# A change to a kernel

A Trainium2 kernel in Tile for eight cores. Each change is traced through the code before it is run; then its result is given, and at the end why.

## The inputs

From the reference program:

~~~python
D_MODEL = 2048
BATCH = 1
SEQ = 256
DEPTH = 2
GRID_W = 64
POOL_WINDOWS = (2, 4, 8, 16)
POOL_GROUPS = 4
POOL_GROUP_W = D_MODEL // 16
POOL_W = POOL_GROUPS * POOL_GROUP_W
ATT_HEAD_DIM = 128
ATT_HEADS = (D_MODEL - POOL_W) // ATT_HEAD_DIM
ATT_KV_HEADS = 4
ATT_GROUP = ATT_HEADS // ATT_KV_HEADS
Q_W = ATT_HEADS * ATT_HEAD_DIM
KV_W = ATT_KV_HEADS * ATT_HEAD_DIM
Q_BLOCK = 128
ROPE_THETA = 10000.0
AB_IN_W = POOL_W + Q_W + 2 * KV_W
AB_OUT_W = POOL_W + Q_W
MLSTM_HEADS = 8
MLSTM_HEAD_DIM = D_MODEL // MLSTM_HEADS
MLSTM_W = MLSTM_HEADS * MLSTM_HEAD_DIM
MLSTM_CHUNK = 64
C_IN_W = 4 * MLSTM_W + 4 * MLSTM_HEADS
FORGET_BIAS = 3.0
D_FF = 5632
CONV_WIDTH = 3
NORM_EPS = 1e-6
kernel_name = "hybrid_pool_gqa_mlstm_convffn_encoder"
_drawn_inputs = setup_float32
def setup_float32(seed: int = 0) -> dict:
    key = jax.random.key(0)
    ks = jax.random.split(key, 20)
    n_even = (DEPTH + 1) // 2
    n_odd = DEPTH // 2
    f32 = jnp.float32
    def dense(k, shape, fan_in):
        return jax.random.normal(k, shape, f32) * (fan_in ** -0.5)
    def gain(k, shape):
        return 1.0 + 0.02 * jax.random.normal(k, shape, f32)
    x = jax.random.normal(ks[0], (BATCH, SEQ, D_MODEL), f32)
    norm_mix = gain(ks[1], (DEPTH, D_MODEL))
    norm_ffn = gain(ks[2], (DEPTH, D_MODEL))
    w_in_ab = dense(ks[3], (n_even, D_MODEL, AB_IN_W), D_MODEL)
    pool_w = dense(ks[4], (n_even, POOL_GROUPS, POOL_GROUP_W, POOL_GROUP_W), POOL_GROUP_W)
    pool_scale = gain(ks[5], (n_even, POOL_W))
    q_norm = gain(ks[6], (n_even, ATT_HEAD_DIM))
    k_norm = gain(ks[7], (n_even, ATT_HEAD_DIM))
    w_out_ab = dense(ks[8], (n_even, AB_OUT_W, D_MODEL), AB_OUT_W)
    w_in_c = dense(ks[9], (n_odd, D_MODEL, C_IN_W), D_MODEL)
    gate_base = jnp.array([0.0, FORGET_BIAS, 0.0, FORGET_BIAS], f32)[None, :, None]
    b_gate_c = (gate_base + 0.1 * jax.random.normal(ks[10], (n_odd, 4, MLSTM_HEADS), f32)).reshape(
        n_odd, 4 * MLSTM_HEADS
    )
    h_norm_c = gain(ks[11], (n_odd, MLSTM_W))
    w_out_c = dense(ks[12], (n_odd, MLSTM_W, D_MODEL), MLSTM_W)
    w_up = dense(ks[13], (DEPTH, D_MODEL, 2 * D_FF), D_MODEL)
    conv_w = dense(ks[14], (DEPTH, CONV_WIDTH, 2 * D_FF), CONV_WIDTH)
    conv_b = 0.02 * jax.random.normal(ks[15], (DEPTH, 2 * D_FF), f32)
    w_down = dense(ks[16], (DEPTH, D_FF, D_MODEL), D_FF)
    return {
        "x": x,
        "norm_mix": norm_mix,
        "norm_ffn": norm_ffn,
        "w_in_ab": w_in_ab,
        "pool_w": pool_w,
        "pool_scale": pool_scale,
        "q_norm": q_norm,
        "k_norm": k_norm,
        "w_out_ab": w_out_ab,
        "w_in_c": w_in_c,
        "b_gate_c": b_gate_c,
        "h_norm_c": h_norm_c,
        "w_out_c": w_out_c,
        "w_up": w_up,
        "conv_w": conv_w,
        "conv_b": conv_b,
        "w_down": w_down,
    }
def setup_float32(seed=0):
    import zlib
    import numpy as np
    out = dict(_drawn_inputs(seed))
    spreads = {}
    factors = {'pool_scale': 4.151,
     'q_norm': 8.0,
     'k_norm': 8.0,
     'h_norm_c': 23.05,
     'norm_ffn': 3.138,
     'conv_b': 3.208}
    for name, (base, spread) in spreads.items():
        noise = np.random.default_rng([zlib.crc32(name.encode()), seed]).standard_normal(out[name].shape)
        drawn = base * np.exp(spread * noise) if base else spread * noise
        out[name] = jnp.asarray(drawn.astype(out[name].dtype))
    for name, factor in factors.items():
        out[name] = (out[name] * factor).astype(out[name].dtype)
    return out
def setup_inputs():
    return {k: jnp.asarray(v).astype(jnp.bfloat16) for k, v in setup_float32(0).items()}
~~~

## The kernel

This version passes the check below. Parts that the changes do not touch are left out, as marked.

~~~python
import numpy as np
import ml_dtypes
import concourse.bass as bass
import concourse.tile as tile
from concourse import mybir
BF = mybir.dt.bfloat16
F32 = mybir.dt.float32
AF = mybir.ActivationFunctionType
OP = mybir.AluOpType
AX = mybir.AxisListType
ALL = ("core_a", "core_b", "hbm")
GROUPS = [list(range(8))]
S = 256
D = 2048
# ... lines 15 to 24 stand in the diff
        "w_out_c": (None, None, ALL),
        "w_down": (None, None, ALL),
    }
def _tables():
    half, quarter = 64, 32
    inv = (1.0 / (np.float32(10000.0) ** (np.arange(0, half, 2, dtype=np.float32) / np.float32(half)))).astype(np.float32)
# ... lines 31 to 44 left out
    common = np.concatenate(
# ... lines 46 to 70 left out
    return rope.astype(np.float32), common, percore, eye, ag
def kernel(tc, ins, outs):
    nc = tc.nc
    V, A, G, T = nc.vector, nc.scalar, nc.gpsimd, nc.tensor
# ... lines 75 to 77 left out
    d_common = nc.inline_tensor(common_np, name="c_common")
# ... lines 79 to 89 left out
    def st(shape, dt=F32, name=None, **k):
        return sb.tile(shape, dt, name=name, **k)
    b_gath = [st([128, 8, 2, 128], BF, f"gath{c}") for c in range(2)]
# ... lines 93 to 96 left out
    b_al = [
        [st([128, 4, NT[c]] if p_[0] == 10 else [128, 8, len(p_), NT[c]], BF, f"al{i}{c}") for i, p_ in enumerate(PIECES)]
        for c in range(2)
    ]
    cc = es.enter_context(
        tc.collective(
            replica_groups=GROUPS,
            shared_outs=[t[:] for t in (*b_gath, *b_xa, b_xm, *b_sa[0], *b_sa[1], b_sam, *b_al[0], *b_al[1])],
# ... lines 105 to 108 left out
    def send(dst, src, pat="R p a f -> S p R a f", **sizes):
        sem = next(sems)
        kw = dict(sizes=sizes) if sizes else {}
        inc = cc.remote_dma_broadcast_einops(dst, src, remote_sem=sem, repeat=pat, **kw)
        cc.wait_inc(sem, inc, acquire=[dst])
    es0 = ExitStack()
    s0 = es0.enter_context(tc.sbuf_pool(name="s0", bufs=1))
    def s0t(shape, dt=F32, name=None, tag=None):
        return s0.tile(shape, dt, name=name, **(dict(tag=tag) if tag else {}))
# ... lines 118 to 124 stand in the diff
        if len(stream) > 16 + WINDOW:
            tc.add_manual_dep(
                inst,
                stream[-1 - WINDOW].name,
# ... lines 129 to 135 stand in the diff
    V.memset(onesb[:], 1.0)
    onesf = st([128, 128], F32, "onesf")
    V.memset(onesf[:], 1.0)
    mhalf = st([128, 8], F32, "mhalf")
    V.memset(mhalf[:], -0.5)
    def rsqrt(o, i, n):
        G.tensor_tensor(o, i, mhalf[:, 0:n], OP.pow)
    def warm(n):
        p = ps([128, 128], name="warm")
        for i in range(n):
            T.matmul(p[:], lhsT=onesb[:], rhs=onesb[:], start=i == 0, stop=i == n - 1)
    idb = st([128, 128], BF, "idb")
    idf = st([128, 128], F32, "idf")
    x_sb = [s0t([128, 2, 1024], BF, f"x_sb{h}", tag=f"x_sb{h}") for h in range(2)]
    A.dma_start(out=idb[:], in_=d_idb[:, :])
    stg0 = s0t([16, 128], BF, "stg0")
    def load_x(i):
        nc.sync.dma_start(
            out=x_sb[i // 2][:, :, 512 * (i % 2) : 512 * (i % 2) + 512],
            in_=ins["x"][0, :, 512 * i : 512 * i + 512].rearrange("(t p) d -> p t d", p=128),
        )
    load_x(0)
    nc.sync.dma_start(out=stg0[:], in_=ins["norm_mix"][0, :].rearrange("(k p) -> k p", p=128))
# ... lines 159 to 161 left out
    wab = ins["w_in_ab"]
# ... lines 163 to 166 left out
    cols = [nc.sync.snap(c) for c in (ck, cv_, c0, c1)]
    def sload(dst, src):
        small.append((dst, src))
    rowv = st([1, 544], BF, "rowv")
    sload(rowv[:, 0:128], ins["q_norm"][0:1, :])
    sload(rowv[:, 128:256], ins["k_norm"][0:1, :])
    rope = s0t([128, 2, 2, 128], F32, "rope")
    sload(rope[:].rearrange("p a b c -> p (a b c)"), d_rope[:, :])
    sload(idf[:], d_idf[:, :])
    pc = st([128, 10], F32, "pc")
    sload(pc[:], d_percore[bass.ds(spid * 128, 128), :])
    agm = s0t([128, 2, 256], BF, "agm")
    sload(agm[:], d_ag[bass.ds(spid * 256, 256), :].rearrange("(a p) t -> p a t", p=128))
    eyep = s0t([128, 128], BF, "eyep")
    sload(eyep[:], d_eyep[bass.ds(spid * 128, 128), :])
    pw = s0t([128, 128], BF, "pw")
# ... lines 183 to 190 stand in the diff
            stg1[2 + 2 * l : 4 + 2 * l, :],
            ins["norm_ffn"][l, bass.ds(spid * 256, 256)].rearrange("(m p) -> m p", p=128),
        )
    sload(stg1[6:7, :], ins["pool_scale"][0:1, bass.ds(j_s * 128, 128)])
    w_ab = st([128, 16, 512], BF, "w_ab", tag="w16")
    hold, small[:] = list(small), []
    for n in range(16):
        kg, i = (n // 2) % 4, n % 2 + 2 * (n // 8)
        wload(
            w_ab[:, 4 * kg : 4 * kg + 4, 128 * i : 128 * i + 128],
            wab[0, 512 * kg : 512 * kg + 512, bass.ds(cols[i], 128)].rearrange("(k p) c -> p k c", p=128),
        )
# ... lines 203 to 225 stand in the diff
    for j in range(4):
        wload(
            wo0[:, 4 * j : 4 * j + 3, :],
            ins["w_out_ab"][0, 128 * (4 + 3 * j) : 128 * (7 + 3 * j), :].rearrange("(k p) c -> p k c", p=128),
        )
    wload(
# ... lines 232 to 250 stand in the diff
        rows = ins["w_down"][l, :, :].rearrange("(r q) c -> r q c", q=FS)
        for r in range(8):
            wload(wr[16 * r : 16 * r + 16, :, :], rows[r, 640:704, :].rearrange("(p a) c -> p a c", a=4))
# ... lines 254 to 261 stand in the diff
    T.transpose(p[:], stg0[:], idb[0:16, 0:16])
    g0 = st([128, 16], F32, "g0")
# ... lines 264 to 270 stand in the diff
            for tt in range(2):
                T.transpose(p[:, i, 128 * tt : 128 * tt + 128], x_sb[dg // 4][:, tt, o : o + 128], idb[:])
        for i in range(2):
            dt = 2 * dg + i
            A.activation(xh[:, dt, :], p[:, i, :], AF.Identity, scale=g0[:, dt : dt + 1])
        for i in range(2):
            dt = 2 * dg + i
# ... lines 278 to 286 stand in the diff
    pkv = [ps([128, 256], name=f"kv{tt}") for tt in range(2)]
    pq = [ps([128, 256], name=f"q{tt}") for tt in range(2)]
    def inproj(k, tt, q):
        sl = slice(128 * tt, 128 * tt + 128)
        p, o, n = (pq[tt], 256, 256) if q else (pkv[tt], 0, 128)
        hi = dict(lhsT=xh[:, k, sl], rhs=w_ab[:, k, o : o + 256], skip_group_check=True)
        lo = dict(lhsT=xl[:, k, sl], rhs=w_ab[:, k, o : o + n], skip_group_check=True)
        if k < 15:
            T.matmul(p[:], start=k == 0, stop=False, **hi)
# ... lines 296 to 308 stand in the diff
    def rope_tables(u):
        for tt in range(2):
            gr = rowb[:, 0:128] if u < 2 else rowb[:, 128:256]
            f = 1.0 if u < 2 else sc
            V.scalar_tensor_tensor(cosg[:, tt, u, :], rope[:, 0, tt, :], f, gr, OP.mult, OP.mult)
            for a in range(2):
# ... lines 315 to 323 left out
    V.tensor_tensor(msx[:], ssx[:, 0, :], ssx[:, 1, :], OP.add)
    V.tensor_scalar(msx[:], msx[:], 1.0 / D, EPS, OP.mult, OP.add)
    rsqrt(rx[:], msx[:], 2)
    V.tensor_scalar(msxe[:], msx[:], EPS, None, OP.mult)
    qT = s0t([128, 2, 256], F32, "qT")
    kT = s0t([128, 256], F32, "kT")
    uv = s0t([128, 2, 2, 128], BF, "uv")
    rq = s0t([128, 2, 3], F32, "rq")
    jk = s0t([128, 128], BF, "jk")
    def vw(z):
        return z.rearrange("p (u a c) -> p u a c", a=2, c=32)
    def rope_unit(tt, us, src):
        u0, n = us[0], len(us)
        ssq = s0t([128, n], F32, f"ssq{tt}{n}")
        for u in us:
            A.activation(jk[:], src[:, 128 * (u - u0) : 128 * (u - u0) + 128], AF.Square, accum_out=ssq[:, u - u0 : u - u0 + 1])
        V.tensor_scalar(ssq[:], ssq[:], 1.0 / 128, msxe[:, tt : tt + 1], OP.mult, OP.add)
        rsqrt(rq[:, tt, u0 : u0 + n], ssq[:], n)
        t1 = s0t([128, n, 128], F32, f"t1{tt}{n}")
        t2 = s0t([128, n, 128], F32, f"t2{tt}{n}")
        t1f, t2f = t1[:].rearrange("p u c -> p (u c)"), t2[:].rearrange("p u c -> p (u c)")
        V.tensor_tensor(t1f, src[:, 0 : 128 * n], cosg[:, tt, u0 : u0 + n].rearrange("p u c -> p (u c)"), OP.mult)
        for a in range(2):
            V.tensor_tensor(
                vw(t2f)[:, :, a, :],
                vw(src[:, 0 : 128 * n])[:, :, 1 - a, :],
# ... lines 350 to 353 left out
        return t1
    def k_T():
        t1k = []
        for tt in range(2):
            t1 = rope_unit(tt, (2,), pkv[tt])
            V.tensor_scalar(t1[:, 0, :], t1[:, 0, :], rq[:, tt, 2:3], None, OP.mult)
            A.activation(uv[:, tt, 1, :], pkv[tt][:, 128:256], AF.Identity, scale=rx[:, tt : tt + 1])
            t1k.append(t1)
        return t1k
    def kT_pe(t1k):
        p = ps([128, 2, 128], name="kT")
        for tt in range(2):
# ... lines 366 to 471 stand in the diff
    class Chunk:
        def __init__(self, c, gcol_, n, l, seeded, gnext):
            self.c, self.g, self.n, self.l, self.seeded, self.gnext = c, gcol_, n, l, seeded, gnext
            self.sl = slice(128 * c, 128 * c + 128)
            self.xa, self.sa = b_xa[c], b_sa[l][c]
            self.msg = st([128, 2, 128], BF, f"msg{n}", tag=f"msg{c}")
            self.sq = st([128, 2, 128], BF, f"sq{n}", tag=f"sqb{c}")
        def send_x(self, p):
            self.p = p
            for m in range(2):
                g = vec[:, self.g + m : self.g + m + 1]
                if self.seeded:
                    V.tensor_scalar(self.msg[:, m, :], p[m][:], g, None, OP.mult)
                    A.activation(self.sq[:, m, :], p[m][:], AF.Square)
                else:
                    V.scalar_tensor_tensor(self.msg[:, m, :], p[m][:], g, xrg[:, m, self.sl], OP.mult, OP.add)
            send(self.xa[:], self.msg[:])
            for m in range(2):
                if self.seeded:
                    A.activation(xres[:, m, self.sl], p[m][:], AF.Copy)
                else:
                    V.tensor_tensor(xres[:, m, self.sl], p[m][:], xres[:, m, self.sl], OP.add)
                    A.activation(self.sq[:, m, :], xres[:, m, self.sl], AF.Square)
        def send_stat(self):
            pss = ps([128, 1], name="pss")
            for m in range(2):
                T.matmul(pss[:], lhsT=self.sq[:, m, :], rhs=onesb[:, 0:1], start=m == 0, stop=m == 1)
            ssm = st([128, 1], F32, f"ssm{self.n}", tag=f"ssm{self.c}")
            V.tensor_copy(ssm[:], pss[:])
            send(self.sa[:], ssm[:], "R p f -> S p (R f)")
            if self.gnext is not None:
# ... lines 503 to 505 left out
        def rstd(self):
            ss = st([128, 1], F32, f"ss{self.n}", tag=f"ss{self.c}")
            V.tensor_reduce(ss[:], self.sa[:], AX.X, OP.add)
            V.tensor_scalar(ss[:], ss[:], 1.0 / D, EPS, OP.mult, OP.add)
            self.rc = st([128, 1], F32, f"rc{self.n}", tag=f"rc{self.c}")
            rsqrt(self.rc[:], ss[:], 1)
        def bcast(self):
# ... lines 513 to 519 stand in the diff
            if seed is not None:
                T.matmul(p[:], lhsT=seed[:, c, 128 * m : 128 * m + 128], rhs=idb[:], start=True, stop=False)
            for k in range(16):
                T.matmul(
                    p[:], lhsT=wo[:, k, 128 * m : 128 * m + 128], rhs=src[c][:, k // 2, k % 2, :],
                    start=seed is None and k == 0, stop=k == 15,
# ... lines 526 to 528 left out
        chunks[0].send_x(a)
        b = [one(1, 0)]
        chunks[0].send_stat()
        b.append(one(1, 1))
        chunks[1].send_x(b)
        chunks[0].rstd()
# ... lines 535 to 563 stand in the diff
    def open_ff(l):
        F_.es = ExitStack()
        F_.p = F_.es.enter_context(tc.sbuf_pool(name=f"ff{l}", bufs=1, reuse_waits="tile"))
        F_.tmps = []
        for t in range(11):
            tm = F_.p.tile([128, 258], F32, name=f"tmp{l}_{t}")
            G.memset(tm[:, 0:1], 0.0)
            G.memset(tm[:, 257:258], 0.0)
            F_.tmps.append(tm)
# ... lines 573 to 594 stand in the diff
            for k in range(16):
# ... lines 596 to 605 stand in the diff
            tmp, c = F_.tmps[e.t], e.c
            V.tensor_tensor(tmp[:, 1 + 128 * c : 129 + 128 * c], e.p[:], chunks[c].rb[:], OP.mult)
        def st_conv0(e):
            a, n, t = 1 + 127 * e.c, NT[e.c], e.t
            e.y = F_.p.tile([128, 129], F32, name=f"y{l}{e.c}{t}", tag="y", bufs=7)
            A.activation(e.y[:, 0:n], F_.tmps[t][:, a : a + n], AF.Identity, scale=cv(1, t), bias=cv(3, t))
# ... lines 612 to 616 left out
        def st_tanh(e):
            np_, n = (64 if e.t == 10 else 128), NT[e.c]
            e.th = F_.p.tile([128, 129], F32, name=f"th{l}{e.c}{e.t}", tag="th", bufs=3)
            A.activation(e.th[0:np_, 0:n], e.y[0:np_, 0:n], AF.Tanh, scale=0.5)
            if e.t == 10:
                e.yv = F_.p.tile([64, 129], F32, name=f"yvr{l}{e.c}", tag="yvr", bufs=2)
                A.activation(e.yv[:, 0:n], e.y[64:128, 0:n], AF.Copy)
# ... lines 624 to 626 left out
        def st_gate2(e, yv):
            np_, n = (64 if e.t == 10 else 128), NT[e.c]
            V.scalar_tensor_tensor(e.dst, e.y[0:np_, 0:n], 0.5, yv[0:np_, 0:n], OP.mult, OP.mult)
            if e.send is not None:
                i, own = e.send
                if PIECES[i][0] == 10:
                    send(b_al[e.c][i][:], own[:], "R (p a) f -> S (R p) a f", a=4)
                else:
                    send(b_al[e.c][i][:], own[:])
# ... lines 636 to 638 left out
        for c, i in [(c, i) for ch in CHUNKS for c in range(2) for i in ch]:
                pc_ = PIECES[i]
                own = fft([64, NT[c]] if pc_[0] == 10 else [128, len(pc_), NT[c]], BF, f"a{i}{l}{c}", f"a{i}{c}")
                for jx, t in enumerate(pc_):
                    for t_ in (t,) if t == 10 else (t, t + 5):
                        e = Step()
                        e.c, e.t, e.send = c, t_, None
                        if t_ == 10 or t_ < 5:
                            e.dst = own[:] if t == 10 else own[:, jx, :]
                            if jx == len(pc_) - 1:
                                e.send = (i, own)
                        steps.append(e)
# ... lines 651 to 657 stand in the diff
                e.p = mm_up(e.c, e.t)
            if k == 1:
                chunks[1].rstd()
            if k == 3:
                chunks[1].bcast()
# ... lines 663 to 670 left out
            if 0 <= k - 2 < len(steps):
# ... lines 672 to 675 left out
                elif e.t < 5:
# ... lines 677 to 680 left out
        for c in range(2):
            al = b_al[c]
            pm = []
            for m in range(2):
                ms = slice(128 * m, 128 * m + 128)
                p = ps([128, NT[c]], name=f"down{l}")
                ops = []
                for i, pc_ in enumerate(PIECES):
                    if pc_[0] == 10:
                        ops += [(wr[:, a, ms], al[i][:, a, :]) for a in range(4)]
                        continue
                    ops += [(wd[:, r, t, ms], al[i][:, r, jx, :]) for r in range(8) for jx, t in enumerate(pc_)]
                for i, (w_, a_) in enumerate(ops):
                    T.matmul(p[:], lhsT=w_, rhs=a_, start=i == 0, stop=i == len(ops) - 1)
                pm.append(p)
            res.append(out_fn(c, pm))
# ... lines 697 to 700 left out
    def mix_prep():
        gt = top.tile([128, 64, 8], F32, name="gt")
        V.tensor_tensor(
            gt[:], wgr[:].rearrange("p k (g h) -> p (k g) h", h=8), pc[:, 0:8].unsqueeze(1).to_broadcast([128, 64, 8]), OP.mult
        )
        with nc.allow_low_precision(reason="one non-zero term"):
            V.tensor_reduce(wg[:].rearrange("p k g -> p (k g)"), gt[:], AX.X, OP.add)
        p = ps([128, 32], name="bg")
        T.matmul(p[:], lhsT=onesb[0:1, :], rhs=rowv[:, 256:288], start=True, stop=True)
        V.tensor_tensor(bgt[:], p[:].rearrange("p (g h) -> p g h", h=8), pc[:, 0:8].unsqueeze(1).to_broadcast([128, 4, 8]), OP.mult)
        V.tensor_reduce(bgb[:], bgt[:], AX.X, OP.add)
        p = ps([128, 256], name="hnb")
        T.matmul(p[:], lhsT=onesb[0:1, :], rhs=rowv[:, 288:544], start=True, stop=True)
# ... lines 714 to 720 left out
    def mix_send(c, pm):
# ... lines 722 to 724 left out
        sl = slice(127 * c, 127 * c + n)
# ... lines 726 to 728 left out
        send(xm[:, :, :, sl], msg[:])
        for m in range(2):
            V.tensor_tensor(xres[:, m, sl], pm[m][:], xres[:, m, sl], OP.add)
            A.activation(sqm[:, m, sl], xres[:, m, sl], AF.Square)
    def mix_stat():
        pss = ps([128, 2], name="pssm")
        for tt in range(2):
            for m in range(2):
                T.matmul(pss[:, tt : tt + 1], lhsT=sqm[:, m, 128 * tt : 128 * tt + 128], rhs=onesb[:, 0:1], start=m == 0, stop=m == 1)
        V.tensor_copy(ssmm[:], pss[:])
        send(sam[:], ssmm[:], "R p f -> S p R f")
        for m in range(2):
            V.tensor_scalar(xrg[:, m, :], xres[:, m, :], vec[:, 4 + m : 5 + m], None, OP.mult)
    pqk = [[ps([128, 256], name=f"qk{i}{m}") for m in range(2)] for i in range(2)]
    def qk_mm(c, i):
        sl = slice(127 * c, 127 * c + NT[c])
        for m in range(2):
            for k in range(16):
                T.matmul(
# ... lines 748 to 758 stand in the diff
    mx_pool = mxes.enter_context(tc.sbuf_pool(name="mx", bufs=1, reuse_waits="tile"))
    def mt(shape, dt=F32, name=None):
        return mx_pool.tile(shape, dt, name=name)
    A.preload_act_table_set("natural_log_exp_and_others")
    ss = mt([128, 2], F32, "ssm")
    V.tensor_reduce(ss[:], sam[:].rearrange("p r t -> p t r"), AX.X, OP.add)
# ... lines 765 to 769 left out
    pg = ps([128, 2, 4], name="gates")
    for tt in range(2):
# ... lines 772 to 775 left out
    for tt in range(2):
# ... lines 777 to 779 left out
    gv = gates[:].rearrange("p t (d g) -> p t d g", g=2)
    lf = mt([128, 2, 2], F32, "lf")
    l1 = mt([128, 2, 2], F32, "l1")
    A.activation(lf[:], gv[:, :, :, 1], AF.Abs)
    A.activation(lf[:], lf[:], AF.Exp, scale=-1.0)
    A.activation(lf[:], lf[:], AF.Ln, bias=1.0)
    A.preload_act_table_set("exp_and_others")
    V.tensor_scalar(l1[:], gv[:, :, :, 1], 0.0, None, OP.min)
    V.tensor_tensor(lf[:], l1[:], lf[:], OP.subtract)
    pb = ps([128, 256], name="rbm")
    for tt in range(2):
        T.matmul(pb[:, 128 * tt : 128 * tt + 128], lhsT=rc[:, tt : tt + 1].to_broadcast([128, 128]), rhs=idf[:], start=True, stop=True)
    rb = mt([128, 256], F32, "rbm")
    A.activation(rb[:], pb[:], AF.Copy)
    low, lowT = common[:, 0, :], common[:, 1, :]
    pf = ps([128, 2, 2], name="F")
# ... lines 796 to 804 left out
    V.tensor_tensor(ac[:], gv[:, :, :, 0].rearrange("p t d -> p d t"), Fc[:], OP.subtract)
    qk = mt([128, 2, 2, 256], BF, "qk")
    def qk_evict(i):
        for m in range(2):
            V.scalar_tensor_tensor(qk[:, i, m, :], pqk[i][m][:], 1.0 / 16 if i == 0 else 1.0, rb[:], OP.mult, OP.mult)
    qk_evict(0)
    qk_mm(1, 1)
    pab = ps([128, 2, 256], name="aB")
    for d_ in range(2):
        for tt in range(2):
            T.matmul(pab[:, d_, 128 * tt : 128 * tt + 128], lhsT=ac[:, d_, tt : tt + 1].to_broadcast([128, 128]), rhs=idf[:], start=True, stop=True)
# ... lines 816 to 821 left out
    def vo_mm(tt, i, at=None):
        p = ps([128, 256], name="vo")
        for k in range(16):
            if at is not None and k == 11:
                at()
            T.matmul(p[:], lhsT=xs(k, tt), rhs=w_vo[:, k, i, :], start=k == 0, stop=k == 15)
# ... lines 828 to 830 left out
    for d_ in range(2):
        V.tensor_tensor(
            Mk[:, d_], Mr[:, d_, :].rearrange("p (t c) -> p t c", t=2), common[:, 2 + d_, :].unsqueeze(1).to_broadcast([128, 2, 128]), OP.add
        )
    E = mt([128, 2, 2, 256], F32, "E")
    A.activation(E[:, 0, 0, 128:256], Mr[:, 0, 128:256], AF.Exp, scale=-1.0, bias=ac[:, 0, 0:1])
    A.activation(E[:, 1, 1, 0:128], Mr[:, 1, 0:128], AF.Exp, scale=-1.0, bias=ac[:, 1, 1:2])
    for d_ in range(2):
        for s_ in range(2):
            A.activation(E[:, d_, s_, 128 * s_ : 128 * s_ + 128], Mk[:, d_, s_, :], AF.Exp, scale=-1.0, bias=ac[:, d_, s_ : s_ + 1])
    A.activation(va[:, 0, :], pv[0][:], AF.Identity, scale=rc[:, 0:1])
    pm = ps([128, 2, 2], name="M")
    for d_ in range(2):
        for tt in range(2):
            T.matmul(pm[:, d_, tt : tt + 1], lhsT=Mr[0:1, d_, 128 * tt : 128 * tt + 128], rhs=onesf[0:1, 0:1], start=True, stop=True)
    pP = ps([128, 2, 256], name="P")
    for s_ in range(2):
        for m in range(2):
            T.matmul(pP[:, s_, :], lhsT=qk[:, 1, m, 128 * s_ : 128 * s_ + 128], rhs=qk[:, 0, m, :], start=m == 0, stop=m == 1)
    emm = mt([128, 2, 2], F32, "emm")
    V.tensor_tensor(emm[:], Fc[:], pm[:], OP.add)
    A.activation(emm[:], emm[:], AF.Exp, scale=-1.0)
    sc_ = mt([128, 2, 2, 256], BF, "sc")
    rng = {(0, 0): slice(0, 256), (1, 0): slice(0, 128), (1, 1): slice(0, 256), (0, 1): slice(128, 256)}
    for (d_, s_), r_ in rng.items():
        V.tensor_tensor(sc_[:, d_, s_, r_], pP[:, s_, r_], E[:, d_, s_, r_], OP.mult)
    pv.append(vo_mm(1, 0))
    A.activation(va[:, 1, :], pv[1][:], AF.Identity, scale=rc[:, 1:2])
    srcs = {(0, 0): (0,), (0, 1): (0, 1), (1, 0): (0, 1), (1, 1): (1,)}
    pd = ps([128, 2, 2], name="den")
    pns = []
    for tt in range(2):
        for d_ in range(2):
            for i, s_ in enumerate(srcs[d_, tt]):
                T.matmul(
                    pd[:, tt, d_ : d_ + 1], lhsT=sc_[:, d_, s_, 128 * tt : 128 * tt + 128], rhs=onesb[:, 0:1],
                    start=i == 0, stop=i == len(srcs[d_, tt]) - 1,
                )
    for tt in range(2):
        p = ps([128, 2, 256], name="num")
        for d_ in range(2):
            for i, s_ in enumerate(srcs[d_, tt]):
                T.matmul(
                    p[:, d_, :], lhsT=sc_[:, d_, s_, 128 * tt : 128 * tt + 128], rhs=va[:, s_, :],
                    start=i == 0, stop=i == len(srcs[d_, tt]) - 1,
                )
        pns.append(p)
# ... lines 878 to 880 left out
    V.reciprocal(dn[:], dn[:])
    y_all = b_gath
# ... lines 883 to 885 left out
    for tt in range(2):
        A.activation(hs[:, tt, :], pns[tt][:, 0, :], AF.Copy, scale=dn[:, tt, 0:1])
        V.scalar_tensor_tensor(hs[:, tt, :], pns[tt][:, 1, :], dn[:, tt, 1:2], hs[:, tt, :], OP.mult, OP.add)
        jh = mt([128, 256], BF, f"jh{tt}")
        A.activation(jh[:], hs[:, tt, :], AF.Square, accum_out=ssh[:, tt : tt + 1])
        V.tensor_scalar(rh[tt][:], ssh[:, tt : tt + 1], 1.0 / 256, EPS, OP.mult, OP.add)
        rsqrt(rh[tt][:], rh[tt][:], 1)
    for tt in range(2):
        V.scalar_tensor_tensor(hs[:, tt, :], hs[:, tt, :], rh[tt][:, 0:1], hn[:], OP.mult, OP.mult)
    def y_out(tt, p_):
        A.activation(og[:, tt, :], p_[:], AF.Tanh, scale=rch[:, tt : tt + 1])
        yn = mt([128, 256], BF, f"yn{tt}")
        V.scalar_tensor_tensor(yn[:], og[:, tt, :], 1.0, hs[:, tt, :], OP.add, OP.mult)
        p = ps([128, 2, 128], BF, name="yT")
        for m in range(2):
            T.transpose(p[:, m, :], yn[:, 128 * m : 128 * m + 128], idb[:])
        yT = mt([128, 2, 128], BF, f"yT{tt}")
        V.tensor_copy(yT[:], p[:])
        send(y_all[tt][:], yT[:])
# ... lines 905 to 907 left out
    chunks = [Chunk(c, 4, f"f1{c}", 1, False, None) for c in range(2)]
    out_proj(chunks, wo1, y_all, None)
    SPLIT = (((0, 127),), ((127, 65), (192, 64)))
    def final(c, pm):
        for m in range(2):
            sl = slice(127 * c, 127 * c + NT[c])
# ... lines 914 to 919 left out
        else:
            fin_all = b_gath[0][0:np_].rearrange("p r (a m) f -> p r a (m f)", a=1)
        if c:
            V.memset(fin[64:65, 1, :], 0.0)
        for i, (a, n) in enumerate(parts):
            p = ps([128, 256], name="fin")
            for m in range(2):
                T.transpose(p[0:n, 128 * m : 128 * m + 128], xres[:, m, a : a + n], idf[:])
            (V.tensor_copy if i == 0 else A.copy)(fin[0:n, i, :], p[0:n, :])
        send(fin_all, fin[:])
        for i, (a, n) in enumerate(parts):
            (nc.sync if i == 0 else nc.scalar).dma_start(
                out=out[0, a : a + n, :].rearrange("p (r c) -> p r c", c=256), in_=fin_all[0:n, :, i, :]
# ... lines 933 to 938 stand in the diff
~~~

## The check

Each version is built for the chip and then run in the instruction-level simulator with its race detector on. The run must end, and the outputs must be finite and agree with the reference within bounds. A version can fail by a data race, a semaphore race, a deadlock, NaN or inf, wrong values, a read of memory that it has not written, or a refusal by the build. The simulator fills memory that was never written with NaN and refuses most reads of bytes that still belong to an earlier tile. Tile gives a tile its slot at its first write; tiles of one tag take their slots in the order in which the code first writes them, while other ready work may be reordered; a deadlock over slots is found when the kernel is built.

## Change 1, to the kernel above

~~~diff
--- before.py
+++ after.py
@@ -15,10 +15,10 @@
 FS = 704
 EPS = 1e-6
 BIG = 1e30
-WINDOW = 2
+WINDOW = 4
 NT = (127, 129)
 PIECES = ((0, 1), (2, 3), (10,), (4,))
-CHUNKS = ((0,), (1, 2, 3))
+CHUNKS = ((0,), (1,), (2, 3))
 def input_shard_spec():
     return {
         "w_out_ab": (None, None, ALL),
@@ -118,7 +118,7 @@
     def ps(shape, dt=F32, name="ps"):
         return pp.tile(shape, dt, name=name, tag="ps")
     stream, small = [], []
-    def wload(dst, src):
+    def wload(dst, src, after=None):
         ins_ = nc.sync.dma_start(out=dst, in_=src)
         inst = getattr(ins_, "ins", ins_)
         stream.append(inst)
@@ -129,7 +129,11 @@
                 mybir.DependencyInfo(mybir.DependencyClass.Sync, mybir.DependencyReason.DATA),
                 reason="stream window",
             )
-        if small:
+        if after is not None:
+            tc.add_manual_dep(
+                inst, after.ins.name, mybir.DependencyInfo(mybir.DependencyClass.Sync, mybir.DependencyReason.DATA), reason="exchange first"
+            )
+        for _ in range(min(2 if len(small) > 8 else 1, len(small))):
             o_, i_ = small.pop(0)
             nc.sync.dma_start(out=o_, in_=i_)
     onesb = st([128, 128], BF, "onesb")
@@ -183,8 +187,8 @@
     sload(pw[:], ins["pool_w"][0, bass.ds(j_s, 1), :, :].rearrange("a c d -> (a c) d"))
     x_own = st([128, 2, 256], BF, "x_own")
     sload(x_own[:], ins["x"][0, :, bass.ds(spid * 256, 256)].rearrange("(a p) d -> p a d", p=128))
-    stg1 = st([51, 128], BF, "stg1")
-    stg2 = st([44, 128], BF, "stg2")
+    stg1 = st([7, 128], BF, "stg1")
+    stgc = [st([11, 4, 128], BF, f"stgc{l}") for l in range(2)]
     sload(stg1[0:2, :], ins["norm_mix"][1, bass.ds(spid * 256, 256)].rearrange("(m p) -> m p", p=128))
     for l in range(2):
         sload(
@@ -203,23 +207,18 @@
         if n in (1, 3):
             load_x(2 + n // 2)
         if n == 3:
-            small.extend(hold)
+            small.extend(hold[:4])
     gofs = nc.sync.snap(spid * FS)
     vofs = nc.sync.snap(spid * FS + 5632)
     def load_conv(l):
-        st_, base = ((stg1, 7), (stg2, 0))[l]
         for gv, o in enumerate((gofs, vofs)):
-            for j in range(3):
-                sload(
-                    st_[base + 15 * gv + 5 * j : base + 15 * gv + 5 * j + 5, :],
-                    ins["conv_w"][l, j, bass.ds(o, 640)].rearrange("(t c) -> t c", c=128),
-                )
-            sload(st_[base + 30 : base + 33, 64 * gv : 64 * gv + 64], ins["conv_w"][l, :, bass.ds(o + 640, 64)])
-            sload(
-                st_[base + 33 + 5 * gv : base + 38 + 5 * gv, :],
-                ins["conv_b"][l, bass.ds(o, 640)].rearrange("(t c) -> t c", c=128),
-            )
-            sload(st_[base + 43 : base + 44, 64 * gv : 64 * gv + 64], ins["conv_b"][l, bass.ds(o + 640, 64)].rearrange("(t c) -> t c", t=1))
+            t5, h = slice(5 * gv, 5 * gv + 5), slice(64 * gv, 64 * gv + 64)
+            cw, cb = ins["conv_w"], ins["conv_b"]
+            sload(stgc[l][t5, 0:3, :], cw[l, :, bass.ds(o, 640)].rearrange("j (t c) -> t j c", c=128))
+            sload(stgc[l][10:11, 0:3, h], cw[l, :, bass.ds(o + 640, 64)].rearrange("j (t c) -> t j c", t=1))
+            sload(stgc[l][t5, 3, :], cb[l, bass.ds(o, 640)].rearrange("(t c) -> t c", c=128))
+            sload(stgc[l][10:11, 3, h], cb[l, bass.ds(o + 640, 64)].rearrange("(t c) -> t c", t=1))
+    small.extend(hold[4:])
     sload(rowv[:, 256:288], ins["b_gate_c"][0:1, :])
     load_conv(0)
     wo0 = st([128, 16, 256], BF, "wo0", tag="wo")
@@ -232,19 +231,19 @@
         wo0[:].rearrange("p (j t) c -> p j t c", t=4)[:, :, 3, :],
         ins["w_out_ab"][0, 0:512, :].rearrange("(k p) c -> p k c", p=128),
     )
-    def load_up(l):
-        tiles = []
-        for ch, (a, n, kn) in enumerate(((0, 256, 4), (256, 448, 2))):
-            w = st([128, 16, 2, n], BF, f"wup{ch}", tag=f"wup{ch}")
-            for kg in range(16 // kn):
-                for gv, o in enumerate((gofs, vofs)):
-                    o_ = nc.sync.snap(o + a)
-                    wload(
-                        w[:, kn * kg : kn * kg + kn, gv, :],
-                        ins["w_up"][l, 128 * kn * kg : 128 * kn * (kg + 1), bass.ds(o_, n)].rearrange("(k p) c -> p k c", p=128),
-                    )
-            tiles.append(w)
-        return tiles
+    def load_up(l, ch, after=None):
+        a, n = ((0, 256), (256, 256), (512, 192))[ch]
+        w = st([128, 16, 2, n], BF, f"wup{ch}", tag=f"wup{ch}")
+        for kg in range(4):
+            for o in (gofs, vofs):
+                o_ = nc.sync.snap(o + a)
+                wload(
+                    w[:, 4 * kg : 4 * kg + 4, int(o is vofs), :],
+                    ins["w_up"][l, 512 * kg : 512 * kg + 512, bass.ds(o_, n)].rearrange("(k p) c -> p k c", p=128),
+                    after,
+                )
+                after = None
+        return w
     def load_down(l):
         w = st([128, 8, 5, 256], BF, "wdn", tag="wdn")
         wr = st([128, 4, 256], BF, "wdr", tag="wdr")
@@ -254,8 +253,8 @@
         for r in range(8):
             wload(w[:, r, :, :], rows[r, 0:640, :].rearrange("(t p) c -> p t c", p=128))
         return w, wr
-    wup0 = load_up(0)
-    wdn0 = load_down(0)
+    wup0 = [load_up(0, 0)]
+    assert not small
     A.preload_act_table_set("exp_and_others")
     warm(30)
     p = ps([128, 16], BF, name="g0")
@@ -264,7 +263,7 @@
     V.tensor_copy(g0[:], p[:])
     xh = s0t([128, 16, 256], BF, "xh")
     xl = s0t([128, 16, 256], BF, "xl")
-    for dg in range(8):
+    def x_T(dg):
         p = ps([128, 2, 256], BF, name="xT")
         for i in range(2):
             o = 128 * ((2 * dg + i) % 8)
@@ -278,9 +277,6 @@
             V.scalar_tensor_tensor(xl[:, dt, :], p[:, i, :], g0[:, dt : dt + 1], xh[:, dt, :], OP.mult, OP.subtract)
     ssx = s0t([128, 2, 2], F32, "ssx")
     junk = s0t([128, 1024], BF, "junk", tag="junk")
-    for h in range(2):
-        for tt in range(2):
-            A.activation(junk[:], x_sb[h][:, tt, :], AF.Square, accum_out=ssx[:, h, tt : tt + 1])
     msx = s0t([128, 2], F32, "msx")
     rx = s0t([128, 2], F32, "rx")
     msxe = s0t([128, 2], F32, "msxe")
@@ -296,13 +292,22 @@
         T.matmul(p[:, 0:n], start=False, stop=False, **lo)
         if k == 15:
             T.matmul(p[:], start=False, stop=True, **hi)
-    for k in range(16):
-        for tt in range(2):
-            inproj(k, tt, 0)
     rowb = st([128, 256], F32, "rowb")
     prow = ps([128, 256], name="rowb")
-    T.matmul(prow[:], lhsT=onesb[0:1, :], rhs=rowv[:, 0:256], start=True, stop=True)
-    V.tensor_copy(rowb[:], prow[:])
+    x_T(0)
+    x_T(1)
+    for dg in range(8):
+        if dg < 6:
+            x_T(dg + 2)
+        if dg == 6:
+            T.matmul(prow[:], lhsT=onesb[0:1, :], rhs=rowv[:, 0:256], start=True, stop=True)
+            V.tensor_copy(rowb[:], prow[:])
+        for k in (2 * dg, 2 * dg + 1):
+            for tt in range(2):
+                inproj(k, tt, 0)
+    for h in range(2):
+        for tt in range(2):
+            A.activation(junk[:], x_sb[h][:, tt, :], AF.Square, accum_out=ssx[:, h, tt : tt + 1])
     cosg = s0t([128, 2, 3, 128], F32, "cosg")
     sing = s0t([128, 2, 3, 128], F32, "sing")
     sc = 128.0**-0.5
@@ -366,106 +371,117 @@
             T.transpose(p[:, tt, :], t1k[tt][:, 0, :], idf[:])
         V.tensor_copy(kT[:], p[:].rearrange("p t c -> p (t c)"))
     def q_T(tt, t1):
-        p = ps([128, 2, 128], name="qT")
-        for u in range(2):
-            T.transpose(p[:, u, :], t1[:, u, :], idf[:])
-        A.activation(qT[:, 0, 128 * tt : 128 * tt + 128], p[:, 0, :], AF.Copy)
-        V.tensor_copy(qT[:, 1, 128 * tt : 128 * tt + 128], p[:, 1, :])
+        for u in (1, 0):
+            p = ps([128, 128], name="qT")
+            T.transpose(p[:], t1[:, u, :], idf[:])
+            if u:
+                V.tensor_copy(qT[:, u, 128 * tt : 128 * tt + 128], p[:])
+            else:
+                A.activation(qT[:, u, 128 * tt : 128 * tt + 128], p[:], AF.Copy)
     psc = [None, None]
     def scores(tq):
-        p = ps([128, 2, 256], name="scores")
+        psc[tq] = [None, None]
         for h in (1, 0):
-            T.matmul(p[:, h, :], lhsT=qT[:, h, 128 * tq : 128 * tq + 128], rhs=kT[:], start=True, stop=True)
-        psc[tq] = p
+            p = psc[tq][h] = ps([128, 256], name="scores")
+            T.matmul(p[:], lhsT=qT[:, h, 128 * tq : 128 * tq + 128], rhs=kT[:], start=True, stop=True)
     t1k = k_T()
     rope_tables(0)
     rope_tables(1)
     for k in range(12):
         for tt in range(2):
             inproj(k, tt, 1)
+        if k == 9:
+            kT_pe(t1k)
     for k in range(12, 16):
         inproj(k, 0, 1)
-    kT_pe(t1k)
     for k in range(12, 16):
         inproj(k, 1, 1)
     t1q0 = rope_unit(0, (0, 1), pq[0])
+    q_T(0, t1q0)
     A.activation(uv[:, 0, 0, :], pq[0][:, 128:256], AF.Identity, scale=rx[:, 0:1])
-    q_T(0, t1q0)
     t1q1 = rope_unit(1, (0, 1), pq[1])
-    A.activation(uv[:, 1, 0, :], pq[1][:, 128:256], AF.Identity, scale=rx[:, 1:2])
     scores(0)
+    po = [ps([128, 128], name="poolatt") for _ in range(2)]
+    def pool_mm(tq):
+        for s_ in range(2):
+            T.matmul(po[tq][:], lhsT=uv[:, s_, 0, :], rhs=agm[:, s_, 128 * tq : 128 * tq + 128], start=s_ == 0, stop=False)
+    att_all = b_gath
+    att = [st([128, 2, 128], BF, f"att{c}") for c in range(2)]
+    mx = s0t([128, 2, 2], F32, "mx")
+    nm = s0t([128, 2, 2], F32, "nm")
+    sm = s0t([128, 2, 2], F32, "sm")
+    rs = s0t([128, 2, 2], F32, "rs")
+    P = [[s0t([128, 256], BF, f"P{tq}{h}") for h in range(2)] for tq in range(2)]
+    PT = [[s0t([128, 2, 128], BF, f"PT{tq}{h}") for h in range(2)] for tq in range(2)]
+    def row_max(tq, h):
+        V.tensor_reduce(mx[:, tq, h : h + 1], psc[tq][h][:], AX.X, OP.max)
+        V.scalar_tensor_tensor(nm[:, tq, h : h + 1], mx[:, tq, h : h + 1], -1.0, rq[:, tq, h : h + 1], OP.mult, OP.mult)
+    def exps(tq, h):
+        A.activation(
+            P[tq][h][:], psc[tq][h][:], AF.Exp, bias=nm[:, tq, h : h + 1], scale=rq[:, tq, h : h + 1],
+            accum_out=sm[:, tq, h : h + 1],
+        )
+    def normalize(tq, h):
+        V.reciprocal(rs[:, tq, h : h + 1], sm[:, tq, h : h + 1])
+        if h:
+            V.tensor_scalar(P[tq][h][:], P[tq][h][:], rs[:, tq, h : h + 1], pc[:, 9:10], OP.mult, OP.mult)
+        else:
+            V.tensor_scalar(P[tq][h][:], P[tq][h][:], rs[:, tq, h : h + 1], None, OP.mult)
+    def transpose_P(tq, h):
+        p = ps([128, 2, 128], BF, name=f"PT{h}")
+        for s_ in range(2):
+            T.transpose(p[:, s_, :], P[tq][h][:, 128 * s_ : 128 * s_ + 128], idb[:])
+        if h:
+            V.tensor_copy(PT[tq][h][:], p[:])
+        else:
+            A.activation(PT[tq][h][:], p[:], AF.Copy)
+    o1 = [s0t([128, 128], BF, f"o1{tq}") for tq in range(2)]
+    def attend1(tq):
+        for s_ in range(2):
+            T.matmul(po[tq][:], lhsT=uv[:, s_, 1, :], rhs=PT[tq][1][:, s_, :], start=False, stop=s_ == 1)
+        V.tensor_copy(o1[tq][:], po[tq][:])
+    def attend0(tq):
+        pa = ps([128, 128], name="att0")
+        for s_ in range(2):
+            T.matmul(pa[:], lhsT=uv[:, s_, 1, :], rhs=PT[tq][0][:, s_, :], start=s_ == 0, stop=s_ == 1)
+        py = ps([128, 128], name="att1")
+        T.matmul(py[:], lhsT=w2[:], rhs=o1[tq][:], start=True, stop=True)
+        A.activation(att[tq][:, 0, :], pa[:], AF.Copy)
+        V.tensor_scalar(att[tq][:, 1, :], py[:], sc2[:, 0:1], None, OP.mult)
+        send(att_all[tq][:], att[tq][:])
+    row_max(0, 1)
+    q_T(1, t1q1)
+    exps(0, 1)
+    row_max(0, 0)
+    scores(1)
+    exps(0, 0)
+    normalize(0, 1)
     p = ps([128, 7], BF, name="vec")
-    T.transpose(p[:], stg1[0:7, :], idb[0:7, 0:7])
+    T.transpose(p[:], stg1[:], idb[0:7, 0:7])
     vec = st([128, 7], F32, "vec")
     V.tensor_copy(vec[:], p[:])
     w2 = s0t([128, 128], BF, "w2")
     V.scalar_tensor_tensor(w2[:], pw[:], pc[:, 8:9], eyep[:], OP.mult, OP.add)
     sc2 = s0t([128, 1], F32, "sc2")
     V.scalar_tensor_tensor(sc2[:], vec[:, 6:7], pc[:, 8:9], pc[:, 9:10], OP.mult, OP.add)
-    poolT = s0t([128, 2, 128], BF, "poolT")
-    def pool_mm():
-        p = ps([128, 2, 128], name="pool")
-        for tq in range(2):
-            for s_ in range(2):
-                T.matmul(p[:, tq, :], lhsT=uv[:, s_, 0, :], rhs=agm[:, s_, 128 * tq : 128 * tq + 128], start=s_ == 0, stop=s_ == 1)
-        A.activation(poolT[:], p[:], AF.Copy)
-    att_all = b_gath
-    att = [st([128, 2, 128], BF, f"att{c}") for c in range(2)]
-    mx = s0t([128, 2, 2], F32, "mx")
-    nm = s0t([128, 2, 2], F32, "nm")
-    sm = s0t([128, 2, 2], F32, "sm")
-    rs = s0t([128, 2, 2], F32, "rs")
-    P = [s0t([128, 2, 256], BF, f"P{tq}") for tq in range(2)]
-    pt = [None, None]
-    PT = [s0t([128, 2, 2, 128], BF, f"PT{tq}", tag=("junk", "PT1")[tq]) for tq in range(2)]
-    def row_max(tq):
-        V.tensor_reduce(mx[:, tq], psc[tq][:], AX.X, OP.max)
-        V.scalar_tensor_tensor(nm[:, tq], mx[:, tq], -1.0, rq[:, tq, 0:2], OP.mult, OP.mult)
-    def exps(tq):
-        for h in (1, 0):
-            A.activation(
-                P[tq][:, h, :], psc[tq][:, h, :], AF.Exp, bias=nm[:, tq, h : h + 1], scale=rq[:, tq, h : h + 1],
-                accum_out=sm[:, tq, h : h + 1],
-            )
-    rsb = [s0t([128, 2, 128], F32, f"rsb{tq}") for tq in range(2)]
-    def transpose_P(tq):
-        pt[tq] = [ps([128, 2, 128], BF, name=f"PT{h}") for h in range(2)]
-        for h in (1, 0):
-            for s_ in range(2):
-                T.transpose(pt[tq][h][:, s_, :], P[tq][:, h, 128 * s_ : 128 * s_ + 128], idb[:])
-        V.tensor_copy(PT[tq][:, 1], pt[tq][1][:])
-        V.reciprocal(rs[:, tq], sm[:, tq])
-        V.tensor_tensor(rs[:, tq, 1:2], rs[:, tq, 1:2], pc[:, 9:10], OP.mult)
-        A.activation(PT[tq][:, 0], pt[tq][0][:], AF.Copy)
-    def attend(tq):
-        pa = [None, None]
-        for h in (1, 0):
-            pa[h] = ps([128, 128], name=f"att{h}")
-            for s_ in range(2):
-                T.matmul(pa[h][:], lhsT=uv[:, s_, 1, :], rhs=PT[tq][:, h, s_, :], start=s_ == 0, stop=s_ == 1)
-        pr_ = ps([128, 2, 128], name="rsb")
-        for h in (1, 0):
-            T.matmul(pr_[:, h, :], lhsT=rs[:, tq, h : h + 1].to_broadcast([128, 128]), rhs=idf[:], start=True, stop=True)
-        A.activation(rsb[tq][:], pr_[:], AF.Copy)
-        o1 = s0t([128, 128], BF, f"o1{tq}")
-        V.tensor_tensor(o1[:], pa[1][:], rsb[tq][:, 1], OP.mult)
-        py = ps([128, 128], name="att1")
-        T.matmul(py[:], lhsT=w2[:], rhs=poolT[:, tq, :], start=True, stop=False)
-        T.matmul(py[:], lhsT=w2[:], rhs=o1[:], start=False, stop=True)
-        V.tensor_tensor(att[tq][:, 0, :], pa[0][:], rsb[tq][:, 0], OP.mult)
-        V.tensor_scalar(att[tq][:, 1, :], py[:], sc2[:, 0:1], None, OP.mult)
-        send(att_all[tq][:], att[tq][:])
-    row_max(0)
-    q_T(1, t1q1)
-    exps(0)
-    pool_mm()
-    scores(1)
-    row_max(1)
-    transpose_P(0)
-    exps(1)
-    attend(0)
-    transpose_P(1)
-    attend(1)
+    A.activation(uv[:, 1, 0, :], pq[1][:, 128:256], AF.Identity, scale=rx[:, 1:2])
+    transpose_P(0, 1)
+    row_max(1, 1)
+    exps(1, 1)
+    normalize(0, 0)
+    transpose_P(0, 0)
+    row_max(1, 0)
+    pool_mm(0)
+    pool_mm(1)
+    attend1(0)
+    exps(1, 0)
+    attend0(0)
+    normalize(1, 1)
+    transpose_P(1, 1)
+    normalize(1, 0)
+    transpose_P(1, 0)
+    attend1(1)
+    attend0(1)
     warm(12)
     xres = st([128, 2, 256], F32, "xres")
     xrg = st([128, 2, 256], F32, "xrg")
@@ -513,7 +529,7 @@
             pb = ps([128, 128], name="rb")
             T.matmul(pb[:], lhsT=self.rc[:].to_broadcast([128, 128]), rhs=idf[:], start=True, stop=True)
             self.rb = st([128, 128], F32, f"rb{self.n}", tag=f"rb{self.c}")
-            A.activation(self.rb[:], pb[:], AF.Copy)
+            return A.activation(self.rb[:], pb[:], AF.Copy)
     def out_proj(chunks, wo, src, seed):
         def one(c, m):
             p = ps([128, 128], name="wout")
@@ -535,29 +551,30 @@
         chunks[1].send_stat()
     chunks = [Chunk(c, 2, f"f0{c}", 0, True, 0) for c in range(2)]
     out_proj(chunks, wo0, att_all, x_own)
-    load_conv(1)
     es0.close()
     top = es.enter_context(tc.sbuf_pool(name="top", bufs=1, reuse_waits="tile"))
     qofs = nc.sync.snap(spid * 256)
-    sload(rowv[:, 288:544], ins["h_norm_c"][0:1, bass.ds(qofs, 256)])
     wgr = st([128, 16, 32], BF, "wgr")
     common = top.tile([128, 4, 128], F32, name="common")
-    sload(common[:].rearrange("p a b -> p (a b)"), d_common[:, :])
-    wload(wgr[:], ins["w_in_c"][0, :, 8192:8224].rearrange("(k p) c -> p k c", p=128))
     w_qk = st([128, 16, 2, 256], BF, "w_qk", tag="w16")
     w_vo = top.tile([128, 16, 2, 256], BF, name="w_vo")
     wo1 = st([128, 16, 256], BF, "wo1", tag="wo")
-    for i in range(4):
+    def load_mixer():
+        load_conv(1)
+        sload(rowv[:, 288:544], ins["h_norm_c"][0:1, bass.ds(qofs, 256)])
+        sload(common[:].rearrange("p a b -> p (a b)"), d_common[:, :])
+        wload(wgr[:], ins["w_in_c"][0, :, 8192:8224].rearrange("(k p) c -> p k c", p=128))
+        for i in range(4):
+            for kg in range(4):
+                wload(
+                    (w_qk, w_vo)[i // 2][:, 4 * kg : 4 * kg + 4, i % 2, :],
+                    ins["w_in_c"][0, 512 * kg : 512 * kg + 512, bass.ds(qofs + 2048 * i, 256)].rearrange("(k p) c -> p k c", p=128),
+                )
         for kg in range(4):
             wload(
-                (w_qk, w_vo)[i // 2][:, 4 * kg : 4 * kg + 4, i % 2, :],
-                ins["w_in_c"][0, 512 * kg : 512 * kg + 512, bass.ds(qofs + 2048 * i, 256)].rearrange("(k p) c -> p k c", p=128),
+                wo1[:, 4 * kg : 4 * kg + 4, :],
+                ins["w_out_c"][0, 512 * kg : 512 * kg + 512, :].rearrange("(k p) c -> p k c", p=128),
             )
-    for kg in range(4):
-        wload(
-            wo1[:, 4 * kg : 4 * kg + 4, :],
-            ins["w_out_c"][0, 512 * kg : 512 * kg + 512, :].rearrange("(k p) c -> p k c", p=128),
-        )
     class FF:
         pass
     F_ = FF()
@@ -573,22 +590,14 @@
     def fft(shape, dt, name, tag):
         return F_.p.tile(shape, dt, name=name, tag=tag)
     open_ff(0)
-    def ffn(l, wup, wdn, chunks, out_fn):
-        p = ps([128, 51], BF, name="convw")
-        nrow = (51, 44)[l]
-        T.transpose(p[:, 0:nrow], (stg1, stg2)[l][:], idb[0:nrow, 0:nrow])
-        cvec = st([128, 51], F32, f"cvec{l}", tag="cvec")
-        V.tensor_copy(cvec[:, 0:nrow], p[:, 0:nrow])
-        cbase = (7, 0)[l]
-        wd, wr = wdn
+    def ffn(l, wup, load_rest, chunks, out_fn):
+        p = ps([128, 4, 12], BF, name="convw")
+        for j in range(4):
+            T.transpose(p[:, j, 0:11], stgc[l][:, j, :], idb[0:11, 0:11])
+        cvec = st([128, 4, 11], F32, f"cvec{l}", tag="cvec")
+        V.tensor_copy(cvec[:], p[:, :, 0:11])
         def cv(j, t):
-            if t < 5:
-                c = 5 * j + t if j < 3 else 33 + t
-            elif t < 10:
-                c = 10 + 5 * j + t if j < 3 else 33 + t
-            else:
-                c = 30 + j if j < 3 else 43
-            return cvec[:, cbase + c : cbase + c + 1]
+            return cvec[:, j, t : t + 1]
         def mm_up(c, t):
             xa = chunks[c].xa
             p = ps([128, 128], name=f"up{l}")
@@ -596,10 +605,10 @@
                 rhs = xa[:, k // 2, k % 2, :]
                 if t == 10:
                     for gv in range(2):
-                        T.matmul(p[64 * gv : 64 * gv + 64, :], lhsT=wup[1][:, k, gv, 384:448], rhs=rhs, start=k == 0, stop=k == 15)
+                        T.matmul(p[64 * gv : 64 * gv + 64, :], lhsT=wup[2][:, k, gv, 128:192], rhs=rhs, start=k == 0, stop=k == 15)
                 else:
-                    ch = int(t % 5 > 1)
-                    o = 128 * (t % 5 - 2 * ch)
+                    ch = t % 5 // 2
+                    o = 128 * (t % 5 % 2)
                     T.matmul(p[:], lhsT=wup[ch][:, k, t // 5, o : o + 128], rhs=rhs, start=k == 0, stop=k == 15)
             return p
         def st_mult(e):
@@ -651,7 +660,8 @@
         lead = 2
         for k in range(lead):
             steps[k].p = mm_up(0, steps[k].t)
-        chunks[0].bcast()
+        gate_ = chunks[0].bcast()
+        wd, wr = load_rest(gate_)
         for k in range(len(steps) + 3):
             if k + lead < len(steps):
                 e = steps[k + lead]
@@ -748,11 +758,17 @@
                     pqk[i][m][:, sl], lhsT=w_qk[:, k, i, 128 * m : 128 * m + 128], rhs=xm[:, k // 2, k % 2, sl],
                     start=k == 0, stop=k == 15, skip_group_check=True,
                 )
-    ffn(0, wup0, wdn0, chunks, mix_send)
+    def rest0(after):
+        wup0.append(load_up(0, 1, after))
+        wup0.append(load_up(0, 2))
+        wdn = load_down(0)
+        load_mixer()
+        return wdn
+    ffn(0, wup0, rest0, chunks, mix_send)
     qk_mm(0, 0)
     mix_stat()
     qk_mm(0, 1)
-    wup1 = load_up(1)
+    wup1 = [load_up(1, ch) for ch in range(3)]
     wdn1 = load_down(1)
     F_.es.close()
     mxes = ExitStack()
@@ -933,6 +949,6 @@
             )
     mxes.close()
     open_ff(1)
-    ffn(1, wup1, wdn1, chunks, final)
+    ffn(1, wup1, lambda after: wdn1, chunks, final)
     F_.es.close()
     es.close()
~~~

### Trace

1. Inventory, in diff order.
 - `WINDOW` goes to 4 and `CHUNKS` to `((0,), (1,), (2, 3))`.
 - `wload` gains `after`, and pops one or two small loads.
 - `stg1` shrinks to [7,128]; `stg2` gives way to two `stgc` [11,4,128].
 - `hold` is split into `[:4]` and `[4:]`; `load_conv` is rewritten.
 - `load_up` makes one of three tiles per call (256, 256, 192 columns). `load_down(0)`, the rest of `load_up(0)` and the mixer loads move into `rest0`, called in `ffn` after `chunks[0].bcast()`.
 - `x_T` interleaves with `inproj`; the `ssx` squares and `prow` move.
 - `kT_pe` moves to k == 9. `q_T` and `scores` use one PSUM tile per head.
 - Attention normalizes `P` before its transpose and accumulates pool plus attention in `po`.
 - `bcast` returns its activation; `ffn` gets a new `cvec` [128,4,11].

2. Does `assert not small` hold? `hold` has 13 entries: two norms, rope, idf, pc, agm, eyep, pw, x_own, the `norm_mix` rows, two `norm_ffn`, `pool_scale`. The first four enter at n == 3 and pop at n = 4 to 7. Then nine, one gate bias and eight conv loads make 18. The `wload` calls up to the assert are 4 + 1 for `wo0` and 8 for `load_up(0, 0)`, so 13. Pops run 18, 16, 14, 12, 10, 8, which is five calls, then one each for eight calls: 0. It holds exactly. In `load_mixer` ten entries meet 1 + 16 + 4 = 21 calls: two at the first, then eight singles, so none is lost.

3. Are all bytes of `stgc[l]` written before `T.transpose(p[:, j, 0:11], stgc[l][:, j, :], idb[0:11, 0:11])`? Rows 0:5 and 5:10 come from `t5`, planes 0:3 from `conv_w` and plane 3 from `conv_b`. Row 10 gets columns 0:64 and 64:128 through `h`. The shapes match: [5,3,128], [1,3,64], [5,128], [1,64]. `stg1` rows 0:2, 2:4, 4:6 and 6:7 are all loaded, so its seven-row transpose reads written bytes.

4. Is the odd count 11 safe in PSUM? The Trainium skill's PSUM page says a 2-byte transpose writes pairs as a 4-byte word and zeroes the half-word after an odd count. The output rows are 12 wide, so j starts at byte 24j, word aligned, and the zero falls on column 11, which `p[:, :, 0:11]` does not read.
 `cv(j, t)` gives gate tiles for t 0 to 4, value tiles for 5 to 9, and the split tile at 10, the same meaning as the old column arithmetic (old t = 5, j = 1: 20, the value row 15 + 5).

5. Do the weight slices agree? `ch = t % 5 // 2` gives 0,0,1,1,2, and `o` 0,128,0,128,0. Tile 2 starts at column 512 with 192 columns: t = 4 takes 0:128, and t = 10 takes 128:192, the columns 640:704. Bytes per partition are 16384 + 16384 + 12288 = 45056, equal to the old 16384 + 28672. `int(o is vofs)` is 0 then 1.

6. Is a `wup` tile indexed before it exists? The first steps are t = 0, 5, 1, 6 of c = 0. The two lead calls use only `wup[0]`. Then `load_rest(gate_)` appends tiles 1 and 2 to the same list, and `wd, wr` are bound before the loop. In the second FFN the list is complete and the lambda returns `wdn1`.

7. Does the new `CHUNKS` break `chunks[1].rb`? The steps are four of c = 0, then four of c = 1, exactly as before for the first eight; `bcast` of chunk 1 stands at k == 3. Each gate tile stays adjacent to its value tile, so `y` with 7 buffers sees the same pairs. Sends keep one per piece and chunk, so the `next(sems)` count does not change.

8. Can the gate deadlock? The first `load_up(0, 1)` load waits on the `rb` activation. That needs `wo0`, the attention exchange and chunk 0's statistics, none loaded by the gated stream: `wo0`, `wup0[0]` and every early small load were traced earlier. Later loads reuse tags `w16` and `wo`, whose earlier readers (`inproj`, `out_proj`) come before the gate. No cycle appears. `after.ins.name` needs an `ins` attribute on the activation's result; `wload` itself hedges with `getattr`, and the printed lines show nothing against it.

9. Is anything moved read too early? `wgr`, `rowv[:, 288:544]` and `common` are now written in `rest0`. Printed readers are in `mix_prep` and after `ffn(0)`. The call of `mix_prep` is in lines left out; its being a function beside `mix_send` does not settle the place. `w_qk` is read in `qk_mm`, called after `ffn(0)`; `stgc[1]` in `ffn(1)`.

10. Input projection: `x_T(0)`, `x_T(1)`, then at dg = 0 `x_T(2)` and k = 0, 1; at dg = 5 `x_T(7)`; dg = 6 and 7 only consume, with `prow` at 6. `inproj(k)` reads `xh[:, k]` from `x_T(k // 2)`, always traced earlier. `ssx` is complete before `msx`. `kT_pe` at k == 9 waits on VectorE work that rests on `pkv`, `rowb` and `rx`, not on later PE work.

11. PSUM slots in attention. The pool's count is left out; the geometry allows eight banks. At `vec`, the live tiles are at most four scores, `pq[1]` and `vec`, six; counting all of these as still live, `PT` makes at most seven. `pq[1]` is released by the `uv[:, 1, 0, :]` activation, whose data inputs are only `pq[1]` and `rx`. By `py(0)`: at most one score tile, `po` twice, `pa`, `py` and perhaps one `PT`. The `po` tiles take slots only at `pool_mm`. Eight suffices.

12. Is the open `po` group disturbed? `pool_mm` starts each tile with `start=s_ == 0, stop=False`; `attend1` continues with `start=False` and stops at s_ = 1. The skill's PSUM page says the start clears bits over the bank. Each `po` has its own padded bank, so the transposes and matmuls between do not clear it.

13. Numerics: head 1 is multiplied by `rs` and `pc[:, 9:10]` before its transpose, where the old code scaled after it by the broadcast of the same product. `w2` then acts on pool plus attention, as the two accumulated matmuls did. In-place bf16 `P` adds one rounding. Both pointer scalars are fp32. `uv[:, 1, 0, :]` is written before `pool_mm(0)`, and `w2` and `sc2` before `attend0`.

14. Space: `stgc` adds 2048 bytes, less 256 for `stg2`; `s0` drops `rsb` (2048) and `poolT` (512) and gains about 1024 for `PT`. The total cannot be formed.

15. Weighing: no fault follows from the printed lines. The riskiest new access is the `stgc` transpose, closed by the 12-wide rows and the full set of row-10 loads; next is the gated load, closed by `wo0` and `load_up(0, 0)` standing before it. The residue is the unseen call of `mix_prep` and SBUF space. The forecast is that the version should pass.

Verdict before the run: it passes the check (chance of passing: 82 in 100).

### Result

The version passed the check.

## Why change 1 passed

A near version produced NaN or inf:

~~~text
concourse.bass_interp.WorkerFailure: Worker process crashed during simulation: 1 (exit code 1), 2 (exit code 1), 3 (exit code 1), 4 (exit code 1), 5 (exit code 1), 6 (exit code 1), 7 (exit code 1), 8 (exit code 1)
Worker 1 raised bass_rust.NonfiniteError: convw_836 has 3712 nan elements, 56.86274509803921%
(The other workers' errors are in this exception's `raised`, and on stderr.)
~~~

From that version to this one (the hunks that bear on the fault; 2 others are left out):

~~~diff
--- before.py
+++ after.py
@@ -134,5 +134,5 @@
                 inst, after.ins.name, mybir.DependencyInfo(mybir.DependencyClass.Sync, mybir.DependencyReason.DATA), reason="exchange first"
             )
-        if small:
+        for _ in range(min(2 if len(small) > 8 else 1, len(small))):
             o_, i_ = small.pop(0)
             nc.sync.dma_start(out=o_, in_=i_)
@@ -212,17 +212,11 @@
     vofs = nc.sync.snap(spid * FS + 5632)
     def load_conv(l):
-        st_, base = ((stg1, 7), (stg2, 0))[l]
         for gv, o in enumerate((gofs, vofs)):
-            for j in range(3):
-                sload(
-                    st_[base + 15 * gv + 5 * j : base + 15 * gv + 5 * j + 5, :],
-                    ins["conv_w"][l, j, bass.ds(o, 640)].rearrange("(t c) -> t c", c=128),
-                )
-            sload(st_[base + 30 : base + 33, 64 * gv : 64 * gv + 64], ins["conv_w"][l, :, bass.ds(o + 640, 64)])
-            sload(
-                st_[base + 33 + 5 * gv : base + 38 + 5 * gv, :],
-                ins["conv_b"][l, bass.ds(o, 640)].rearrange("(t c) -> t c", c=128),
-            )
-            sload(st_[base + 43 : base + 44, 64 * gv : 64 * gv + 64], ins["conv_b"][l, bass.ds(o + 640, 64)].rearrange("(t c) -> t c", t=1))
+            t5, h = slice(5 * gv, 5 * gv + 5), slice(64 * gv, 64 * gv + 64)
+            cw, cb = ins["conv_w"], ins["conv_b"]
+            sload(stgc[l][t5, 0:3, :], cw[l, :, bass.ds(o, 640)].rearrange("j (t c) -> t j c", c=128))
+            sload(stgc[l][10:11, 0:3, h], cw[l, :, bass.ds(o + 640, 64)].rearrange("j (t c) -> t j c", t=1))
+            sload(stgc[l][t5, 3, :], cb[l, bass.ds(o, 640)].rearrange("(t c) -> t c", c=128))
+            sload(stgc[l][10:11, 3, h], cb[l, bass.ds(o + 640, 64)].rearrange("(t c) -> t c", t=1))
     small.extend(hold[4:])
     sload(rowv[:, 256:288], ins["b_gate_c"][0:1, :])
@@ -261,4 +255,5 @@
         return w, wr
     wup0 = [load_up(0, 0)]
+    assert not small
     A.preload_act_table_set("exp_and_others")
     warm(30)
@@ -597,18 +592,11 @@
     open_ff(0)
     def ffn(l, wup, load_rest, chunks, out_fn):
-        p = ps([128, 51], BF, name="convw")
-        nrow = (51, 44)[l]
-        T.transpose(p[:, 0:nrow], (stg1, stg2)[l][:], idb[0:nrow, 0:nrow])
-        cvec = st([128, 51], F32, f"cvec{l}", tag="cvec")
-        V.tensor_copy(cvec[:, 0:nrow], p[:, 0:nrow])
-        cbase = (7, 0)[l]
+        p = ps([128, 4, 12], BF, name="convw")
+        for j in range(4):
+            T.transpose(p[:, j, 0:11], stgc[l][:, j, :], idb[0:11, 0:11])
+        cvec = st([128, 4, 11], F32, f"cvec{l}", tag="cvec")
+        V.tensor_copy(cvec[:], p[:, :, 0:11])
         def cv(j, t):
-            if t < 5:
-                c = 5 * j + t if j < 3 else 33 + t
-            elif t < 10:
-                c = 10 + 5 * j + t if j < 3 else 33 + t
-            else:
-                c = 30 + j if j < 3 else 43
-            return cvec[:, cbase + c : cbase + c + 1]
+            return cvec[:, j, t : t + 1]
         def mm_up(c, t):
             xa = chunks[c].xa
~~~

The easiest place to break was the staged small loads. `sload` only appends to `small`; the DMA is emitted when a later `wload` pops it. With most `wload` calls moved into `load_rest`, which runs after the transposes of the convolution rows in `ffn`, everything those transposes read must already be popped.

Here 9 + 1 + 8 = 18 entries meet 5 + 8 = 13 calls. Up to two pops while `len(small) > 8` take 18 to 8 in five calls, then eight single pops reach 0; `assert not small` confirms it.

The near version popped one per call and had twelve convolution loads: 22 entries, 13 popped, so nine, one, and only the first three convolution loads. Rows left unwritten: 3 split taps, 5 gate biases, 1 split bias, 15 value taps, 5 value biases, where the split rows share both halves. That is 29 of 51, and 29 × 128 = 3712, or 56.86%, exactly the message for `convw`. The rule comes from the code, that a queued load exists only once popped, and from the simulator's NaN fill of unwritten memory.

In the kernel before change 1, all `wload` calls of `load_up(0)` and `load_down(0)` came before `ffn` and drained the queue.

The trace in hindsight. Step 2 decided it: 18 entries against 13 calls, draining to exactly 0, recounted and right. Step 3 added that the eight loads cover all eleven rows, and step 4 that the 12-wide rows keep the odd transpose count harmless.

No conclusion in the steps is false. Step 10 misnames one input: in the printed `rope_unit` the factor `rq` rests on `msxe`, not on `rx`, which scales only `uv`; its finding that `kT_pe` waits on no later PE work stands.

Step 9 left the place of the `mix_prep` call open, step 11 rested on an unprinted PSUM pool count, step 8 on the activation result having `ins`, and step 14 on a space total that could not be formed. The pass settles these for the build and simulator; the chip was not run.

To carry over. When loads are queued and issued only as a side effect of later calls, and those calls are moved after a reader, count queue entries against the calls traced before that reader and check the queue is empty there.
